# A change to a kernel

A Trainium2 kernel in raw Bass. Each change is traced through the code before it is run; then its result is given, and at the end why.

## The inputs

From the reference program:

~~~python
D_MODEL = 1024
BATCH = 1
SEQ = 512
DEPTH = 2
N_MIXERS = 2
N_A_LAYERS = (DEPTH + 1) // 2
N_B_LAYERS = DEPTH // 2
DIL_CONFIGS = ((128, 1), (512, 4), (2048, 16))
N_GROUPS = len(DIL_CONFIGS)
A_HEADS = 8
A_HEAD_DIM = 128
A_WIDTH = A_HEADS * A_HEAD_DIM
A_QKV_COLS = 3 * N_GROUPS * A_WIDTH
B_HEADS = 8
Q_LORA = 256
KV_LORA = 128
NOPE_DIM = 128
ROPE_DIM = 64
V_DIM = 128
QK_DIM = NOPE_DIM + ROPE_DIM
B_IN_COLS = Q_LORA + KV_LORA + ROPE_DIM
D_FF = 4 * D_MODEL
ROPE_THETA = 10000.0
EPS = 1e-6
Q_BLOCK = 128
NEG_FILL = -1e30
DEPTH_2 = 1
D_MIX = D_MODEL
D_ATTN = D_MIX // 2
D_LRU = D_MIX - D_ATTN
HEAD_DIM = 64
V_DIM_2 = 2 * HEAD_DIM
N_ATTN_HEADS = D_ATTN // V_DIM_2
N_LRU_BLOCKS = 8
LRU_BLOCK = D_LRU // N_LRU_BLOCKS
CONV_WIDTH = 4
CONV_PAD = (CONV_WIDTH // 2, CONV_WIDTH - 1 - CONV_WIDTH // 2)
LRU_C = 8.0
MIX_IN = 3 * D_ATTN + 2 * D_LRU
D_FF_2 = ((8 * D_MODEL // 3 + 127) // 128) * 128
N_SUB = 3
_first_inputs = second_inputs
def setup_inputs(seed=0):
    out = dict(first_inputs(seed))
    for name, value in second_inputs(seed + 1).items():
        if name != "x":
            out[name + "_2"] = value
    return out
def setup_inputs(seed=0):
    import zlib
    import numpy as np
    out = dict(_drawn_inputs(seed))
    spreads = {}
    factors = {'norm_mix': 3.663,
     'a_q_gain': 8.0,
     'a_k_gain': 8.0,
     'b_q_a_gain': 8.0,
     'b_kv_a_gain': 4.324,
     'b_q_gain': 8.0,
     'b_k_gain': 8.0,
     'b_ada_2': 4.08,
     'norm_g_2': 4.033,
     'lru_lambda_2': 25.167,
     'conv_w_2': 5.209,
     'conv_b_2': 8.0,
     'lru_w_gate_2': 5.924,
     'lru_b_gate_2': 8.0}
    for name, (base, spread) in spreads.items():
        noise = np.random.default_rng([zlib.crc32(name.encode()), seed]).standard_normal(out[name].shape)
        drawn = base * np.exp(spread * noise) if base else spread * noise
        out[name] = __import__('jax').numpy.asarray(drawn.astype(out[name].dtype))
    for name, factor in factors.items():
        out[name] = (out[name] * factor).astype(out[name].dtype)
    return out
~~~

## The kernel

This version passes the check below. Parts that the changes do not touch are left out, as marked.

~~~python
from contextlib import ExitStack
import numpy as np
import concourse.bass as bass
from concourse import mybir
F32 = mybir.dt.float32
F32R = mybir.dt.float32r
I32 = mybir.dt.int32
ALU = mybir.AluOpType
ACT = mybir.ActivationFunctionType
AX = mybir.AxisListType
P = 128
T = 512
RES = 4
D = 1024
KT = D // P
# ... lines 16 to 22 left out
FFN_CHUNKS = 4
# ... lines 24 to 31 left out
U_AO = U_A + A_UNITS
U_F0 = U_AO + KT
U_BIN = U_F0 + FFN_CHUNKS * 16
U_BK = U_BIN + 4
U_BV = U_BK + 1
U_BQ = U_BV + 1
U_BO = U_BQ + 3
U_F1 = U_BO + KT
U_S1 = U_F1 + FFN_CHUNKS * 16
U_MI = U_S1 + 2 * 3 * HALF
U_MO = U_MI + 20
U_S2 = U_MO + KT
UNITS = U_S2 + 2 * 3 * HALF
PRE_V = 16
R2 = U_AO
R3 = U_S1
def slot(u):
    if u < R2:
        return u % 3
# ... lines 51 to 56 stand in the diff
def _cols():
    n = 0
    for name, width in (("norm_mix", 16), ("norm_ffn", 16), ("a_q_gain", 3), ("a_k_gain", 3),
                        ("b_q_a_gain", 2), ("b_kv_a_gain", 1), ("b_q_gain", 2), ("b_k_gain", 2),
                        ("b_ada", 72), ("norm_g", 48), ("subln", 1), ("conv_w", 16),
                        ("conv_b", 4), ("gate_b", 16), ("lru_lambda", 8), ("freq", 1), ("eps", 1), ("eps_b", 1),
                        ("one", 1), ("halfpi", 1)):
        COLS[name] = (n, width)
        n += width
    return n
N_COLS = _cols()
def build(nc, stream, x_in, cols_in, crow_in, lam_in, pos_in, ada_in, gate_in, rope_in, consts_in, mask_in, out, stop="all"):
    with ExitStack() as ctx:
# ... lines 70 to 175 left out
        S = {}
        names = ("col_in E_hi E_lo gz mm lo hi raw0 raw1 raw2 raw3 x_in0 x_in1 par_in tab_in msk_in pre_a pre_v pre_p btab gw_in cpos_in out_st "
                 "A_evac A_sq A_sh A_sl A_ms A_ln A_rst A_qn A_rt A_rope A_vt A_V A_S A_pad A_mx A_exp A_p A_T A_pt "
                 "A_PV A_oH A_oL ada0 ada1 ada2 crow_in c_silu AD ADc adp "
                 "BI_ev BI_sq BI_ms BI_ln BI_rst BI_s BI_hi BI_lo B_out B_ea B_ed B_kg B_kq B_kqh B_rot B_t B_rp B_qg B_qs B_ql B_pk "
                 "Q_ms Q_ln Q_rs Q_T Q_rq P_sq P_ms P_ln P_rst P_s P_hi P_lo P_qh B_S B_mx B_nmx B_exp B_pn B_T B_pt B_PV B_oH B_oL "
                 "tb_v tb_x mz M_cv M_hs M_ev M_rot M_c M_qk M_vt M_V M_xc M_g M_sig M_tanh M_exp M_a2 M_m2 M_sqrt M_bx M_h "
                 "M_ge M_th M_gl M_rec M_rh M_rl C_rd C_w C_o")
        for n in names.split():
            S[n] = ctx.enter_context(nc.semaphore(n))
        for n in ("F_r F_s F_hi F_lo F_x Sw_g Sw_s Sw_hi Sw_lo Sw_out Sw_y R_x MO_y N_sq N_ms N_ln N_rst N_s N_hi N_lo "
                  "F_t N_ac Y_ac Y_sq Y_ms Y_ln Y_rst Y_x").split():
            S[n] = ctx.enter_context(nc.semaphore(n))
        CREDIT = {"mm": 3, "lo": 3, "A_mx": 2, "A_T": 2, "A_PV": 1, "A_pt": 2, "A_oL": 1,
                  "AD": 3, "ADc": 1, "F_x": 4, "F_s": 2, "F_lo": 2, "B_oL": 1}
        for n, (m, count) in {"C_S": ("B_S", 32), "C_mx": ("B_mx", 32), "C_nmx": ("B_nmx", 32), "C_exp": ("B_exp", 32),
                              "C_T": ("B_T", 32), "C_pt": ("B_pt", 32), "C_PV": ("B_PV", 32), "C_sq": ("P_sq", 8),
                              "C_ms": ("P_ms", 8), "C_ln": ("P_ln", 8), "C_rst": ("P_rst", 8), "C_s": ("P_s", 16),
                              "C_hi": ("P_hi", 16), "C_lo": ("P_lo", 8)}.items():
            S[n] = S[m]
            CREDIT[n] = count
        def after(name, idx):
            v = idx + 1 + CREDIT.get(name, 0)
            return S[name], (max(v, 0) if isinstance(v, int) else v)
# ... lines 200 to 210 left out
        def b_out(e):
            def ends_unit(f):
                return f in (7, 15, 19, 23, 27)
            if ends_unit(e):
                return after("mm", {7: U_BK, 15: U_BV, 19: U_BQ, 23: U_BQ + 1, 27: U_BQ + 2}[e])
            return after("B_out", sum(not ends_unit(f) for f in range(e)))
        rq = small[:, 8:40]
        def sum_event(nn, last=True):
            return sum(8 if n in (5, 6) else 2 for n in range(nn + last)) - last
# ... lines 220 to 228 left out
        def sw_out(ph, half, o):
            if o == KT - 1:
                return after("mm", (U_S1, U_S2)[ph] + 33 * half + 32)
            return after("Sw_out", (2 * ph + half) * (KT - 1) + o)
        @block.sync
        def _(sp):
# ... lines 235 to 255 left out
            with sp.Fori(1, A_UNITS // 3) as i:
                for j in range(3):
                    load_unit(i * 3 + j, j, 0)
            for u in range(U_AO, U_F0):
                load_unit(u, slot(u), 0)
            def ffn_loads(layer):
                sp.wait_ge(*after(("A_oL", "B_oL")[layer], HEADS - 1))
                sp.dma_start(crow[:], crow_in).then_inc(S["crow_in"], 16)
                if layer == 0:
                    sp.dma_start(b_cos[:], rope_in[2]).then_inc(S["btab"], 16)
                    sp.dma_start(b_sin[:], rope_in[3]).then_inc(S["btab"], 16)
                with sp.Fori(0, FFN_CHUNKS) as i:
                    for j in range(16):
                        load_unit((U_F0, U_F1)[layer] + i * 16 + j, slot((U_F0, U_F1)[layer] + j), 0)
                        if 2 <= j < 2 + ADA_TILES:
                            load_ada((4 * layer + i) * ADA_TILES + j - 2, (j - 2) % 3)
            ffn_loads(0)
            for u in range(U_BIN, U_F1):
                load_unit(u, slot(u), 0)
            ffn_loads(1)
            loop = (UNITS - U_S1) // 3
            with sp.Fori(0, loop) as i:
                for j in range(3):
                    load_unit(U_S1 + i * 3 + j, slot(U_S1 + j), 0)
            for u in range(U_S1 + 3 * loop, UNITS):
                load_unit(u, slot(u), 0)
# ... lines 282 to 313 left out
        def _(pe):
            credits(pe, "mm", "A_T", "A_PV")
# ... lines 316 to 319 left out
            def unit(u, sl, o, xh, xl, ready=None):
                pe.wait_ge(*after("lo", u))
                for k in range(KT):
                    if ready:
                        pe.wait_ge(*ready(k))
                    last = mm3(o, tile_of(w_hi, sl, k), tile_of(w_lo, sl, k), xh[:, k, :], xl[:, k, :], k == 0, k == KT - 1)
                last.then_inc(S["mm"], 1)
            def unit_pair(u, slots, outs, xh, xl, ready):
                pe.wait_ge(*after("lo", u + 1))
                for k in range(KT):
                    pe.wait_ge(*ready(k))
                    for sl, o in zip(slots, outs):
                        last = mm3(o, tile_of(w_hi, sl, k), tile_of(w_lo, sl, k), xh[:, k, :], xl[:, k, :], k == 0, k == KT - 1)
                        if k == KT - 1:
                            last.then_inc(S["mm"], 1)
# ... lines 335 to 347 left out
            def transposes(src, o, n):
                for b in range(n):
                    last = nc.tensor.transpose(o[:, b * P:(b + 1) * P], src[:, b * P:(b + 1) * P], ident[:])
                return last
            def a_post(h, j, par):
                if j == 0:
                    pe.wait_ge(*after("A_V", 3 * h - 1))
                elif j <= 6:
# ... lines 356 to 385 left out
            def a_values(g, r):
# ... lines 387 to 391 left out
                for b in (1, 2):
                    last = nc.tensor.matmul(bank(6, P, r * P), a_v[:, b, r * P:(r + 1) * P], a_pt[:, r, (b + 1) * P:(b + 2) * P],
                                            start=(r == 0 and b == 1), stop=(r == 3 and b == 2), skip_group_check=True)
                if r == 3:
                    out = bank(6).rearrange("p (r i) -> p r i", r=RES)
                    for t in range(4):
                        for c in range(2):
                            u = (t + c) % 4
                            last = nc.tensor.matmul(out[:, :, 32 * t:32 * t + 32], a_v[:, 0, u * P:(u + 1) * P],
                                                    a_pt[:, :, c * P + 32 * t:c * P + 32 * t + 32],
                                                    start=False, stop=(c == 1), skip_group_check=True)
                last.then_inc(S["A_PV"], 1)
# ... lines 404 to 422 left out
            def outward(u0, xh, xl, ready, free, kind, nn):
                pe.wait_ge(*free(1))
                unit_pair(u0, (slot(u0), slot(u0 + 1)), (bank(0), bank(1)), xh, xl, ready)
                for o in range(2, KT):
                    pe.wait_ge(*free(o))
                    unit(u0 + o, slot(u0 + o), bank(o % 4), xh, xl)
                if kind == "Y":
                    collected_sums(kind, nn)
            def ffn(layer, i, first=False, last=False):
                u0 = (U_F0, U_F1)[layer]
                c = 4 * layer + i
                for j in range(16):
                    if first and j in (0, 2):
                        pe.wait_ge(*after("R_x", 8 * layer + 5 + j))
                    if j < 4:
                        pe.wait_ge(*after("F_x", 8 * c + j - 4))
                    elif j < 12:
                        pe.wait_ge(*after("F_s", 8 * c + j - 4))
                    else:
                        pe.wait_ge(*after("F_x", 8 * c + j - 12))
                    sl = slot(u0 + j)
                    if j == 1:
                        unit_pair(u0 + 16 * i, (slot(u0), sl), (bank(0), bank(1)), *FFN_IN[layer], norm_ready(1 + 2 * layer))
                        if first:
                            collected_sums("N", 1 + 2 * layer)
                    elif 2 <= j < 8:
                        unit(u0 + 16 * i + j, sl, bank(j % 4), *FFN_IN[layer])
                    elif j == 9:
                        unit_pair(u0 + 16 * i + 8, (slot(u0 + 8), sl), (bank(0), bank(1)), f_hi, f_lo,
                                  lambda k: after("F_lo", 8 * c + k))
                    elif j >= 10:
                        unit(u0 + 16 * i + j, sl, bank(j % 4), f_hi, f_lo)
                if last and layer == 1:
                    collected_sums("N", 4)
            def swiglu(ph, half):
                u0 = (U_S1, U_S2)[ph] + 33 * half
                c = 2 * ph + half
                for n in range(30):
# ... lines 461 to 463 left out
                    elif e >= 0:
                        pe.wait_ge(*after("Sw_s", HALF * c + e // 2))
                    elif c > 0:
                        pe.wait_ge(*after("Sw_y", 8 * c + e))
                    o = bank(n % 6)
                    if n < 2:
                        if n == 1:
                            unit_pair(u0, (slot(u0), slot(u0 + 1)), (bank(0), bank(1)), h_hi, h_lo, norm_ready((4, 6)[ph]))
                        continue
                    if n < 22:
                        unit(u0 + n, slot(u0 + n), o, h_hi, h_lo)
                        continue
                    d = n - 22
                    for k in range(HALF):
                        w = HALF * d + k
                        u = u0 + 22 + w // KT
# ... lines 480 to 483 left out
                        m = mm3(o, tile_of(w_hi, slot(u), w % KT), tile_of(w_lo, slot(u), w % KT),
                                s_hi[:, k, :], s_lo[:, k, :], k == 0, k == HALF - 1)
                        if w % KT == KT - 1:
                            m.then_inc(S["mm"], 1)
# ... lines 488 to 529 left out
            with pe.Fori(0, 3) as i:
# ... lines 531 to 535 left out
            ffn(0, 0, first=True)
            with pe.Fori(1, FFN_CHUNKS - 1) as i:
                ffn(0, i)
            ffn(0, FFN_CHUNKS - 1, last=True)
            def b_bank_free(e):
                if e < 20:
                    pe.wait_ge(*(after("BI_ev", e) if e < 4 else b_evacuated(e - 4)))
                elif e < 24:
# ... lines 544 to 546 left out
            def b_key_tile(e):
                b_bank_free(e)
                sl = slot(U_BK)
                return mm3(bank(e % 4), tile_of(w_hi, sl, e), tile_of(w_lo, sl, e), b_lh[:, 0, :], b_ll[:, 0, :], True, True)
            def b_value_tile(e):
# ... lines 552 to 554 left out
                whi, wlo = (w[:, slot(U_BV), half * 512:(half + 1) * 512] for w in (w_hi, w_lo))
# ... lines 556 to 559 left out
            def b_query_tile(e):
                b_bank_free(e)
                for k in range(2):
                    u, w = divmod(2 * (e - 16) + k, KT)
                    sl = slot(U_BQ + u)
                    last = mm3(bank(e % 4), tile_of(w_hi, sl, w), tile_of(w_lo, sl, w), b_lh[:, 1 + k, :], b_ll[:, 1 + k, :],
                               k == 0, k == 1)
                return last
# ... lines 568 to 577 left out
            def b_query_sums(g):
# ... lines 579 to 583 left out
                for t in range(4):
                    last = nc.tensor.matmul(o[32 * t:32 * t + 32, :], ones[:, 0:32], b_sqn[:, t, :], start=False, stop=True,
                                            skip_group_check=True)
                last.then_inc(S["Q_ms"], 1)
# ... lines 588 to 593 left out
            unit_pair(U_BIN, (slot(U_BIN), slot(U_BIN + 1)), (bank(0), bank(1)), h_hi, h_lo, norm_ready(2))
            collected_sums("N", 2)
            pe.wait_ge(*after("F_x", 30))
            unit(U_BIN + 2, slot(U_BIN + 2), bank(2), h_hi, h_lo)
# ... lines 598 to 600 left out
            unit(U_BIN + 3, slot(U_BIN + 3), bank(3), h_hi, h_lo)
# ... lines 602 to 617 left out
            for e in range(16, 28):
                if e % 4 == 0:
                    pe.wait_ge(*after("lo", U_BQ + (e - 16) // 4))
# ... lines 621 to 648 left out
            def b_values(m):
# ... lines 650 to 656 left out
                for b in range(RES):
                    last = nc.tensor.matmul(bank(4 + h % 2, P, r * P), b_v[:, b, h * P:(h + 1) * P],
                                            b_pt[:, m % 2, b * P:(b + 1) * P], start=(b == 0), stop=(b == 3))
                last.then_inc(S["B_PV"], 1)
            for m in range(4 * HEADS + 3):
                h, r = divmod(m, 4)
                if m < 4 * HEADS:
                    if r == 0:
                        pe.wait_ge(*after("P_lo", h))
# ... lines 666 to 682 left out
            ffn(1, 0, first=True)
            with pe.Fori(1, FFN_CHUNKS - 1) as i:
                ffn(1, i)
            ffn(1, FFN_CHUNKS - 1, last=True)
# ... lines 687 to 711 left out
            for n in range(20):
                if n == 0:
                    unit_pair(U_MI, (slot(U_MI), slot(U_MI + 1)), (bank(0), bank(1)), h_hi, h_lo, norm_ready(5))
                if n >= 2:
                    pe.wait_ge(*after("M_ev", n - 2))
                    unit(U_MI + n, slot(U_MI + n), bank(n % 2), h_hi, h_lo)
# ... lines 718 to 723 left out
            def c_step(m, scores=True, turn=True, values=True):
                if scores:
# ... lines 726 to 729 left out
                    for s in range(2):
                        half = slice(64 * s, 64 * s + 64)
                        last = nc.tensor.matmul(bank(2 * (m % 2) + s), m_qk[half, hd, r * P:(r + 1) * P], m_qk[half, 4 + hd, :],
                                                start=True, stop=True)
                    last.then_inc(S["C_S"], 1)
# ... lines 735 to 739 left out
                if values:
# ... lines 741 to 746 left out
                    for b in range(RES):
                        last = nc.tensor.matmul(bank(6, P, r * P), m_v[:, hd, b * P:(b + 1) * P],
                                                m_wt[:, (m - 3) % 2, b * P:(b + 1) * P], start=(b == 0), stop=(b == 3))
                    last.then_inc(S["C_PV"], 1)
# ... lines 751 to 762 left out
            outward(U_MO, h_hi, h_lo, mixed, lambda o: after("MO_y", o - 4), "Y", 1)
            x_sums(6)
            swiglu(1, 0)
            swiglu(1, 1)
        @block.scalar
        def _(act):
            A = nc.scalar.activation
            def split(u, u0=None, more=0):
                u0 = u if u0 is None else u0
# ... lines 772 to 778 stand in the diff
                if k >= 2 or nn > 0:
                    act.wait_ge(*after("N_ms", sum_event(nn, False) + k - 2))
                A(sq[:, k % 2, :], src, ACT.Square).then_inc(S["N_sq"], 1)
            def collected_squares(kind, nn, k, src, ready):
                act.wait_ge(*ready)
                if k >= 2:
                    act.wait_ge(*collected(kind, nn, max(k - 2, 1)))
                elif kind == "N" and nn > 0:
                    act.wait_ge(*after("N_ms", sum_event(nn, False) - 1))
                elif nn > 0:
# ... lines 789 to 798 left out
            def norm(nn, free, shift=None):
                act.wait_ge(*after("N_ms", sum_event(nn)))
                inverse_root(bank(7), rst[:, 0, :], D, "N_ln", nn, "N_rst")
                if free is not None:
                    act.wait_ge(*after("mm", free))
# ... lines 804 to 811 left out
            def a_head(h, par, project=True, attend=True, h0=0):
                more = (h - h0) * 3
                for j in range(9):
                    n = 9 * h + j
                    if project:
                        split(U_A + n + 2, U_A + 9 * h0 + j + 2, more)
                        act.wait_ge(*after("mm", U_A + n))
                        if j < 2:
                            act.wait_ge(*after("A_vt", 3 * h - 2 + j))
                        elif j == 6:
# ... lines 822 to 857 left out
            def outward(u0, rx, nn):
                for o in range(KT):
                    split(u0 + o + 2)
# ... lines 861 to 865 left out
            def condition(layer):
                act.wait_ge(S["crow_in"], 16 * (layer + 1))
                A(cexp[:], crow[:], ACT.Exp, scale=-1.0).then_inc(S["c_silu"], 1)
            def ffn(layer, i, first=False, last=False):
                u0 = (U_F0, U_F1)[layer]
                c = 4 * layer + i
                for j in range(16):
                    u = u0 + 16 * i + j
                    if first and j == 2:
                        nn = 1 + 2 * layer
                        act.wait_ge(*after("N_ms", sum_event(nn)))
# ... lines 877 to 883 stand in the diff
                        act.wait_ge(*after("F_s", 8 * c + j - 2))
                        A(f_r[:, j % 2, :], bank(j % 4), ACT.Relu).then_inc(S["F_r"], 1)
                    if 1 <= j < 9:
                        act.wait_ge(*after("F_s", 8 * c + j - 1))
                        if j == 1:
                            act.wait_ge(*after("mm", u0 + 16 * i - 1))
                        A(f_hi[:, j - 1, :], f_s[:, (j - 1) % 2, :], ACT.Copy).then_inc(S["F_hi"], 1)
                    if last and j >= 9:
                        collected_squares("N", 2 + 2 * layer, j - 9, x[:, j - 9, :], after("F_x", 8 * c + j - 9))
                        if layer == 0:
                            gained_high(j - 9, col("norm_mix", 8 + j - 9))
                if last:
                    collected_squares("N", 2 + 2 * layer, 7, x[:, 7, :], after("F_x", 8 * c + 7))
                    if layer == 0:
                        gained_high(7, col("norm_mix", 15))
            def swiglu(ph, half):
                u0 = (U_S1, U_S2)[ph] + 33 * half
                c = 2 * ph + half
                act.preload_act_table_set("silu_and_others")
                for j in range(33):
                    split(u0 + j + 2)
                    if j < 22 and j % 2 == 0:
                        q = HALF * c + j // 2
                        act.wait_ge(*after("mm", u0 + j))
                        act.wait_ge(*after("Sw_s", q - 2))
                        A(s_g[:, q % 2, :], bank(j % 6), ACT.Silu).then_inc(S["Sw_g"], 1)
                    if 2 <= j <= 22 and j % 2 == 0:
                        q = HALF * c + j // 2 - 1
                        act.wait_ge(*after("Sw_s", q))
                        if j == 2 and c > 0:
                            act.wait_ge(*after("mm", u0 - 1))
# ... lines 915 to 946 left out
            def first_evac(j, p, b, free):
                act.wait_ge(*after("mm", U_A + p))
# ... lines 949 to 956 left out
            split(0)
# ... lines 958 to 961 left out
            split(1)
            for k in range(2, KT):
                first_square(k)
            split(2)
            split(3)
            act.wait_ge(*after("N_ms", sum_event(0)))
            inverse_root(bank(7), a_s[:, 0, :], D, "N_ln", 0, "N_rst")
            split(4)
# ... lines 970 to 980 left out
            split(5)
            first_root(0)
            for j in range(2, 6):
                first_evac(j, j + 1, (0, 0, 3, 4, 5, 0)[j], j - 2)
                first_split(j)
                split(j + 4)
                first_root(j - 1)
            split(10)
            first_root(5)
            first_evac(7, 7, 1, 5)
            first_evac(8, 8, 0, 5)
            with act.Fori(0, 3) as i:
                a_head(2 * i + 1, 1, h0=1)
                a_head(2 * i + 2, 0, h0=2)
# ... lines 995 to 1008 stand in the diff
            def b_latent_square(n, src, s, free):
                act.wait_ge(*after("BI_ev", src))
                act.wait_ge(*free)
                A(sq[:, s, :], b_lat[:, src, :], ACT.Square).then_inc(S["BI_sq"], 1)
            def b_latent_high(t):
                act.wait_ge(*after("BI_s", t))
                A(b_lh[:, t, :], nrm[:, t % 2, :], ACT.Copy).then_inc(S["BI_hi"], 1)
            def b_evac(e):
                act.wait_ge(*b_out(e))
                if e < 8:
                    dst = b_kn[:, e, :]
                else:
                    half, tok = divmod(e - 8, 4)
                    dst = b_v[:, tok, half * 512:(half + 1) * 512]
                A(dst, bank(e % 4), ACT.Copy).then_inc(S["B_ea"], 1)
            def b_query_rope(c):
                e = 16 + c
                act.wait_ge(*b_out(e))
                A(b_qr[:, c, :], bank(e % 4), ACT.Copy, scale=col("b_q_gain", 1)).then_inc(S["B_qg"], 1)
                A(b_sqr[:, c, :], bank(e % 4), ACT.Square).then_inc(S["B_qs"], 1)
# ... lines 1029 to 1042 left out
            def b_key_square(h):
                act.wait_ge(*after("B_ea" if h % 2 == 0 else "B_ed", h // 2))
                if h >= 2:
                    act.wait_ge(*after("P_ms", h - 2))
                else:
                    act.wait_ge(*after("BI_ms", 1 + h))
                A(sq[:, h % 2, :], b_kn[:, h, :], ACT.Square).then_inc(S["P_sq"], 1)
# ... lines 1050 to 1054 left out
            def b_key_high(h):
                par = h % 2
                half = slice(64 * par, 64 * par + 64)
                act.wait_ge(*after("P_s", 2 * h))
                if h >= 2:
                    act.wait_ge(*after("B_S", 4 * (h - 2) + 3))
                elif h == 1:
                    act.wait_ge(*after("Q_T", 1))
                A(b_kh[:, par, :], nrm[:, 0, :], ACT.Copy).then_inc(S["P_hi"], 1)
                act.wait_ge(*after("P_s", 2 * h + 1))
# ... lines 1065 to 1074 stand in the diff
            A(b_kr[:], b_lat[:, 1, :], ACT.Copy, scale=col("b_k_gain", 1)).then_inc(S["B_kg"], 1)
            split(U_BK)
            act.wait_ge(*after("BI_ms", 0))
            inverse_root(bank(4), rst[:, 0, :], 128, "BI_ln", 0, "BI_rst")
            b_latent_high(0)
            split(U_BV)
            b_latent_square(1, 2, 0, after("BI_ms", 0))
            b_latent_square(2, 3, 1, after("N_ms", sum_event(2)))
# ... lines 1083 to 1102 stand in the diff
            b_query_nope(1)
            b_key_high(0)
            b_query_nope(2)
            b_query_nope(3)
            b_key_root(1)
            split(U_BO + 1)
            b_query_nope(4)
            b_query_root(0)
            for h in range(5, HEADS):
                b_query_nope(h)
# ... lines 1113 to 1127 left out
            for m in range(4 * HEADS + 2):
# ... lines 1129 to 1132 left out
                    b_exp(m)
                if m == 0:
                    b_query_root(1)
                if r == 0 and 1 <= h and h + 1 < HEADS:
                    b_key_root(h + 1)
                if r == 1 and h + 1 < HEADS:
                    b_key_high(h + 1)
                if r == 2 and h + 2 < HEADS:
                    b_key_square(h + 2)
                if r == 3 and h >= 1:
# ... lines 1143 to 1148 stand in the diff
                ffn(1, i)
            ffn(1, FFN_CHUNKS - 1, last=True)
            def ada_col(sub, kind, k):
                c = 24 * sub + 8 * kind + k
                return ada[:, c:c + 1]
            act.dma_start(c_pos[:], pos_in).then_inc(S["cpos_in"], 16)
            act.wait_ge(*after("adp", 6))
            norm(4, U_S1 - 9, lambda k: ada_col(0, 0, k))
            act.preload_act_table_set("silu_and_others")
            swiglu(0, 0)
# ... lines 1159 to 1164 left out
            def m_evac(n):
                u = U_MI + n
                split(u + 2)
                act.wait_ge(*after("mm", u))
# ... lines 1169 to 1171 left out
                elif n < 8:
# ... lines 1173 to 1248 left out
            act.wait_ge(*after("mm", U_MO - 1))
# ... lines 1250 to 1265 left out
            for o in range(KT):
                split(U_MO + o + 2)
# ... lines 1268 to 1276 left out
        def _(dve):
            V = nc.vector
            credits(dve, "A_mx", "A_oL", "AD", "ADc", "F_x", "F_s", "F_lo", "B_oL")
            def norm(nn, gain, shift=None, src=None):
                def low(k):
                    dve.wait_ge(*after("N_hi", 8 * nn + k))
                    if shift is None:
                        V.tensor_tensor(h_lo[:, k, :], nrm[:, k % 2, :], f32(h_hi[:, k, :]), ALU.subtract).then_inc(S["N_lo"], 1)
                    else:
                        V.scalar_tensor_tensor(out=h_lo[:, k, :], in0=nrm[:, k % 2, :], scalar=shift(k), in1=f32(h_hi[:, k, :]),
                                               op0=ALU.add, op1=ALU.subtract).then_inc(S["N_lo"], 1)
                dve.wait_ge(*after("N_rst", nn))
                for k in range(KT):
# ... lines 1290 to 1293 left out
                    if k >= 1:
                        low(k - 1)
                low(7)
# ... lines 1297 to 1305 left out
            def low(u, sl):
                dve.wait_ge(*after("hi", u))
                V.tensor_tensor(w_lo[:, sl, :], raw[:, sl, :], f32(w_hi[:, sl, :]), ALU.subtract).then_inc(S["lo"], 1)
# ... lines 1309 to 1318 left out
            def first_scaled(p, out, src, r):
                dve.wait_ge(*after("mm", U_A + p))
# ... lines 1321 to 1334 left out
            low(0, 0)
# ... lines 1336 to 1338 left out
            low(1, 1)
            for k in range(2, 7):
                collect("N", 0, k)
            low(2, 2)
            low(3, 0)
# ... lines 1344 to 1347 left out
            dve.wait_ge(*after("N_rst", 0))
# ... lines 1349 to 1353 left out
            low(4, 1)
# ... lines 1355 to 1361 left out
            def a_rope(h, j, par):
# ... lines 1363 to 1373 left out
                if not isinstance(h, int) or h >= 2:
# ... lines 1375 to 1384 left out
            def a_value(h, j):
                dve.wait_ge(*after("A_vt", 3 * h + j - 6))
                if not isinstance(h, int) or h >= 1:
                    dve.wait_ge(*after("A_PV", 4 * h - 1))
                V.tensor_copy(a_v[:, j - 6, :], bank(7)).then_inc(S["A_V"], 1)
            def a_head(h, par, project=True, attend=True):
                g = h - 1
                for j in range(9):
# ... lines 1393 to 1408 left out
                    if project:
                        low(9 * h + j + 2, (j + 2) % 3)
# ... lines 1411 to 1426 left out
            low(5, 2)
# ... lines 1428 to 1430 left out
            for j in range(2, 6):
                a_square_low(0, j)
                low(j + 4, (j + 4) % 3)
                a_rope(0, j - 1, 0)
            low(10, 1)
# ... lines 1436 to 1438 left out
            with dve.Fori(0, 3) as i:
# ... lines 1440 to 1443 left out
            def outward(u0, nn):
                for o in range(KT):
                    low(u0 + o + 2, slot(u0 + o + 2))
# ... lines 1447 to 1449 left out
                        gained_low(nn, o - 1, col("norm_ffn", 4 * (nn - 1) + o - 1), FFN_IN[nn // 2])
                    dve.wait_ge(*after("mm", u0 + o))
                    V.tensor_tensor(x[:, o, :], x[:, o, :], bank(o % 4), ALU.add).then_inc(S["R_x"], 1)
                gained_low(nn, 7, col("norm_ffn", 4 * (nn - 1) + 7), FFN_IN[nn // 2])
            def condition(layer):
                dve.wait_ge(*after("c_silu", 4 * layer))
                V.tensor_scalar(cexp[:], cexp[:], 1.0, None, ALU.add).then_inc(S["c_silu"], 1)
                dve.wait_ge(*after("c_silu", 4 * layer + 1))
                V.reciprocal(cexp[:], cexp[:]).then_inc(S["c_silu"], 1)
# ... lines 1459 to 1470 stand in the diff
                        V.tensor_tensor(f_s[:, j % 2, :], f_r[:, j % 2, :], bank(j % 4), ALU.mult).then_inc(S["F_s"], 1)
                    if 1 <= j < 9:
                        dve.wait_ge(*after("F_hi", 8 * c + j - 1))
                        V.tensor_tensor(f_lo[:, j - 1, :], f_s[:, (j - 1) % 2, :], f32(f_hi[:, j - 1, :]), ALU.subtract) \
                         .then_inc(S["F_lo"], 1)
                    if j < ADA_TILES:
                        dve.wait_ge(S[f"ada{j % 3}"], 16 * (3 * c + j // 3 + 1))
                        if j == 0:
                            dve.wait_ge(*after("ADc", c - 1))
                        V.tensor_tensor_reduce(out=ada_raw[:, j % 3, :], in0=ada_raw[:, j % 3, :], in1=crow[:], scale=1.0, scalar=0.0,
                                               op0=ALU.mult, op1=ALU.add, accum_out=small[:, j:j + 1]).then_inc(S["AD"], 1)
                    if j == 10:
                        dve.wait_ge(*after("AD", ADA_TILES * c + ADA_TILES - 1))
                        V.tensor_copy(ada[:, bass.ds(ADA_TILES * c, ADA_TILES)], small[:, 0:ADA_TILES]).then_inc(S["ADc"], 1)
                    if last and j >= 10:
                        collect("N", 2 + 2 * layer, j - 9)
                    if last and j >= 9 and layer == 0:
                        gained_low(2, j - 9, col("norm_mix", 8 + j - 9))
                    if j >= 8:
                        dve.wait_ge(*after("mm", u))
                        o = j - 8
                        down = bank(j % 4)
                        if j == 8:
                            dve.wait_ge(*after("N_rst", 1 + 2 * layer))
                        dve.wait_ge(*after("F_x", 8 * c + o - 1))
                        V.tensor_tensor(nrm[:, 1, :], down, rst[:, 1, :], ALU.mult).then_inc(S["F_t"], 1)
                        dve.wait_ge(*after("F_t", 8 * c + o))
                        V.tensor_tensor(x[:, o, :], x[:, o, :], nrm[:, 1, :], ALU.add).then_inc(S["F_x"], 1)
# ... lines 1499 to 1509 stand in the diff
            link(V.reciprocal(w_, w_))
            dve.wait_ge(*after("pre_a", 3))
            link(V.tensor_tensor(w_, w_, small[:, 16:24], ALU.mult))
            link(V.tensor_tensor(w_, w_, z_, ALU.add))
            link(V.tensor_tensor(w_, w_, e_, ALU.mult))
            link(V.tensor_scalar(z_, lam, -1.0, 0.0, ALU.mult, ALU.max))
            link(V.tensor_tensor(u_, w_, z_, ALU.add))
            link(V.tensor_scalar(w_, u_, 8.0, None, ALU.mult))
            link(V.tensor_scalar(z_, u_, -8.0, None, ALU.mult))
            dve.wait_ge(*after("pre_a", 0))
            link(V.tensor_tensor(small[:, 57:58], small[:, 15:16], small[:, 14:15], ALU.subtract))
# ... lines 1521 to 1530 stand in the diff
            def b_latent_scaled(t):
                dve.wait_ge(*after("BI_rst", min(t, 1)))
                gain, src = (col("b_kv_a_gain"), 0) if t == 0 else (col("b_q_a_gain", t - 1), t + 1)
                V.scalar_tensor_tensor(out=nrm[:, t % 2, :], in0=b_lat[:, src, :], scalar=gain, in1=rst[:, min(t, 1), :],
                                       op0=ALU.mult, op1=ALU.mult).then_inc(S["BI_s"], 1)
            def b_latent_low(t):
                dve.wait_ge(*after("BI_hi", t))
                V.tensor_tensor(b_ll[:, t, :], nrm[:, t % 2, :], f32(b_lh[:, t, :]), ALU.subtract).then_inc(S["BI_lo"], 1)
            def b_evac(e):
                dve.wait_ge(*b_out(e))
                if e < 8:
                    dst = b_kn[:, e, :]
                else:
                    half, tok = divmod(e - 8, 4)
                    dst = b_v[:, tok, half * 512:(half + 1) * 512]
                V.tensor_copy(dst, bank(e % 4)).then_inc(S["B_ed"], 1)
            def b_rope(n):
                dst = b_qr[:, n - 1, :] if n else b_kr[:]
                dve.wait_ge(*after("B_rot", n))
                dve.wait_ge(*(after("B_rp", n - 1) if n else after("B_kq", 0)))
                V.tensor_tensor(b_tmp[:], bank(7), b_sin[:], ALU.mult).then_inc(S["B_t"], 1)
                V.tensor_tensor(dst, dst, b_cos[:], ALU.mult).then_inc(S["B_t"], 1)
                dve.wait_ge(*after("B_t", 2 * n + 1))
                V.tensor_tensor(dst, dst, b_tmp[:], ALU.add).then_inc(S["B_rp"], 1)
            def b_query_low(h):
                dve.wait_ge(*after("B_qs", 4 + h))
                V.tensor_tensor(h_lo[:, h, :], bank((20 + h) % 4), f32(h_hi[:, h, :]), ALU.subtract).then_inc(S["B_ql"], 1)
            def b_query_scale(g):
                dve.wait_ge(*after("Q_T", g))
                V.tensor_copy(rq[:, 16 * g:16 * g + 16].rearrange("p (t r) -> p t r", r=RES),
                              bank(7).rearrange("p (r t d) -> p t r d", r=RES, t=4)[:, :, :, 0]).then_inc(S["Q_rq"], 1)
            def b_key_scaled(h):
                dve.wait_ge(*after("P_rst", h))
                if h:
                    dve.wait_ge(*after("P_lo", h - 1))
                V.scalar_tensor_tensor(out=nrm[:, 0, :], in0=b_kn[:, h, :], scalar=small[:, 60:61], in1=rst[:, h % 2, :],
                                       op0=ALU.mult, op1=ALU.mult).then_inc(S["P_s"], 1)
                V.tensor_tensor(nrm[:, 1, :], b_kr[:], rst[:, h % 2, :], ALU.mult).then_inc(S["P_s"], 1)
            def b_key_low(h):
                par = h % 2
                half, other = (slice(64 * p, 64 * p + 64) for p in (par, 1 - par))
                if h >= 2:
                    dve.wait_ge(*after("B_S", 4 * (h - 2) + 3))
                dve.wait_ge(*after("P_hi", 2 * h))
                V.tensor_tensor(b_kl[:, par, :], nrm[:, 0, :], f32(b_kh[:, par, :]), ALU.subtract)
                dve.wait_ge(*after("P_hi", 2 * h + 1))
                V.tensor_tensor(b_krl[:, par, :], nrm[:, 1, :], f32(b_krh[:, par, :]), ALU.subtract)
                dve.wait_ge(*after("P_qh", h))
# ... lines 1579 to 1587 stand in the diff
            V.tensor_tensor(b_krq[64:128, :], b_tmp[64:128, :], f32(b_krq[64:128, :]), ALU.subtract).then_inc(S["B_kq"], 1)
            low(U_BK, slot(U_BK))
            b_latent_scaled(0)
            b_latent_low(0)
            b_latent(2)
            low(U_BV, slot(U_BV))
            V.tensor_tensor(small[:, 60:61], col("b_q_gain", 0), col("b_k_gain", 0), ALU.mult)
            V.memset(pick[0:64, 0:32], 1.0)
            V.memset(pick[0:64, 32:64], 0.0)
            V.memset(pick[64:128, 0:32], 0.0)
            V.memset(pick[64:128, 32:64], 1.0).then_inc(S["B_pk"], 1)
            b_latent(3)
            for e in range(1, 8, 2):
                b_evac(e)
            low(U_BQ, slot(U_BQ))
# ... lines 1603 to 1614 stand in the diff
                b_rope(1 + c)
            b_query_low(0)
            b_query_low(1)
            b_rope(4)
            b_key_low(0)
            low(U_BO, slot(U_BO))
            for h in range(2, 5):
                b_query_low(h)
            b_key_scaled(1)
            low(U_BO + 1, slot(U_BO + 1))
# ... lines 1625 to 1648 left out
                if m:
                    b_probs(m - 1)
                if m == 1:
                    b_query_scale(1)
                if r == 1 and 1 <= h and h + 1 < HEADS:
                    b_key_scaled(h + 1)
                if r == 2 and h + 1 < HEADS:
                    b_key_low(h + 1)
                if r == 3 and h >= 1:
                    b_output(h - 1)
# ... lines 1659 to 1668 stand in the diff
            def gains(n):
                c = COLS["norm_g"][0] + 8 * n
                return cols[:, c:c + 8]
            dve.wait_ge(*after("ADc", 7))
            V.tensor_tensor(ada[:], ada[:], cols[:, COLS["b_ada"][0]:COLS["b_ada"][0] + 72], ALU.add).then_inc(S["adp"], 1)
            dve.wait_ge(*after("adp", 0))
            for sub in range(3):
                V.scalar_tensor_tensor(out=ada_cols(sub, 1), in0=ada_cols(sub, 1), scalar=1.0, in1=gains(2 * sub),
                                       op0=ALU.add, op1=ALU.mult).then_inc(S["adp"], 1)
                V.scalar_tensor_tensor(out=ada_cols(sub, 2), in0=ada_cols(sub, 2), scalar=(0.5, 1.0, 0.5)[sub],
# ... lines 1679 to 1705 left out
            def swiglu(ph, half):
                c = 2 * ph + half
                u0 = (U_S1, U_S2)[ph] + 33 * half
# ... lines 1709 to 1711 left out
                ready = u0 + 2
                def lows(end):
                    nonlocal ready
                    while ready < min(end, UNITS):
                        low(ready, slot(ready))
                        ready += 1
                for jj in range(HALF):
                    q = HALF * c + jj
                    lows(u0 + 2 * jj + 3)
# ... lines 1721 to 1725 left out
                    dve.wait_ge(*after("mm", u0 + 2 * jj + 1))
# ... lines 1727 to 1731 left out
                    lows(u0 + 2 * jj + 4)
                product_low(HALF * c + HALF - 1, HALF - 1)
                for d in range(KT):
                    lows(min(u0 + 25 + (HALF * d + HALF - 1) // KT, u0 + 35))
# ... lines 1736 to 1803 left out
            for n in range(20):
                low(U_MI + n + 2, slot(U_MI + n + 2))
# ... lines 1806 to 1867 left out
            for o in range(KT):
                low(U_MO + o + 2, slot(U_MO + o + 2))
                if o >= 2:
                    collect("Y", 1, o - 1)
                dve.wait_ge(*after("mm", U_MO + o))
# ... lines 1873 to 1922 left out
def kernel(**inputs):
# ... lines 1924 to 1932 left out
    def ffn_units(w1, w2):
        up, down = units_by_column(w1), tiles(w2)
        for c in range(FFN_CHUNKS):
# ... lines 1936 to 2002 left out
~~~

## The check

Each version is built for the chip and then run in the instruction-level simulator with its race detector on. The run must end, and the outputs must be finite and agree with the reference within bounds. A version can fail by a data race, a semaphore race, a deadlock, NaN or inf, wrong values, a read of memory that it has not written, or a refusal by the build. The simulator fills memory that was never written with NaN and refuses most reads of bytes that still belong to an earlier tile. The race detector takes semaphore waits and drains, with what follows from them, as order. Queue order serves between TensorE's matmuls and transposes, except in the row-tile case below; on another engine it does not order a compute instruction's write after an earlier compute instruction's read, whatever the distance. It also counts as data races, when nothing orders them, two engines on one PSUM bank and 32-partition quadrant, reads included; two matmuls from different row tiles of one tiling mode into one bank and quadrant; and two Pool instructions in which different Q7 cores both read or both write the same 16 partitions, the cores being counted from each operand's start partition. A wait on an engine's compute instruction covers its earlier compute instructions. Most reads of SBUF or PSUM bytes last written under another tensor's name are refused, padding included.

## Change 1, to the kernel above

~~~diff
--- before.py
+++ after.py
@@ -51,6 +51,8 @@
     if u < R3:
         return (u - R2) % 4
     return ((R3 - R2) % 4 + (u - R3) % 3) % 4
+def slot_before(u):
+    return max((v for v in range(u) if slot(v) == slot(u)), default=u - 4)
 def slot_use(u):
     return sum(slot(v) == slot(u) for v in range(u))
 COLS = {}
@@ -772,7 +774,7 @@
                 if u0 >= UNITS:
                     return
                 act.wait_ge(S[f"raw{slot(u0)}"], 16 * (slot_use(u0) + more + 1))
-                act.wait_ge(*after("mm", u - 3))
+                act.wait_ge(*after("mm", slot_before(u) if isinstance(u, int) else u - 3))
                 A(w_hi[:, slot(u0), :], raw[:, slot(u0), :], ACT.Copy).then_inc(S["hi"], 1)
             def squares(nn, k, src, ready):
                 act.wait_ge(*ready)
@@ -877,7 +879,7 @@
                         inverse_root(bank(7), rst[:, 1, :], D, "N_ln", nn, "N_rst", -1.0)
                     if last:
                         split(u + 2)
-                    else:
+                    elif not (first and j < 2):
                         split(u + 2, u0 + j + 2, 4 * i)
                     if j < 8:
                         act.wait_ge(*after("mm", u))
@@ -995,14 +997,16 @@
             a_head(7, 1, h0=7)
             a_head(8, 0, project=False)
             outward(U_AO, ("R_x", 0), 1)
+            split(U_F0 + 2)
+            split(U_F0 + 3)
             condition(0)
             lam = COLS["lru_lambda"][0]
             A(small[:, 16:24], cols[:, lam:lam + 8], ACT.Abs).then_inc(S["pre_a"], 1)
             act.wait_ge(*after("pre_a", 1))
             A(small[:, 24:32], small[:, 16:24], ACT.Exp, scale=-1.0).then_inc(S["pre_a"], 1)
+            ffn(0, 0, first=True)
             act.wait_ge(*after("pre_v", 1))
             A(small[:, 16:24], small[:, 32:40], ACT.Ln).then_inc(S["pre_a"], 1)
-            ffn(0, 0, first=True)
             with act.Fori(1, FFN_CHUNKS - 1) as i:
                 ffn(0, i)
             ffn(0, FFN_CHUNKS - 1, last=True)
@@ -1065,10 +1069,10 @@
                 A(b_krh[:, par, :], nrm[:, 1, :], ACT.Copy).then_inc(S["P_hi"], 1)
                 act.wait_ge(*after("B_rp", 1 + h // 2))
                 A(b_qs[half, par, :], b_qr[half, h // 2, :], ACT.Copy).then_inc(S["P_qh"], 1)
+            split(U_BIN + 2)
+            split(U_BIN + 3)
             act.wait_ge(*after("N_ms", sum_event(2)))
             inverse_root(bank(7), rst[:, 1, :], D, "N_ln", 2, "N_rst")
-            split(U_BIN + 2)
-            split(U_BIN + 3)
             b_latent_square(0, 0, 0, after("N_ms", sum_event(2)))
             act.wait_ge(*after("BI_ev", 1))
             A(b_krq[:], b_lat[:, 1, :], ACT.Square).then_inc(S["B_kqh"], 1)
@@ -1083,20 +1087,20 @@
             split(U_BQ)
             for e in range(0, 8, 2):
                 b_evac(e)
+            b_key_square(0)
             act.wait_ge(*after("BI_ms", 2))
             inverse_root(bank(5), rst[:, 1, :], 256, "BI_ln", 1, "BI_rst")
-            b_key_square(0)
-            split(U_BQ + 1)
+            b_evac(8)
             b_latent_high(1)
             b_latent_high(2)
-            for e in range(8, 16, 2):
-                b_evac(e)
+            b_evac(10)
+            b_evac(12)
+            split(U_BQ + 1)
+            b_evac(14)
             split(U_BQ + 2)
             b_key_square(1)
-            for c in range(2):
-                b_query_rope(c)
             b_key_root(0)
-            for c in range(2, 4):
+            for c in range(4):
                 b_query_rope(c)
             split(U_BO)
             b_query_nope(0)
@@ -1143,6 +1147,8 @@
                     b_output(h - 1)
             b_output(7)
             outward(U_BO, ("R_x", 8), 3)
+            split(U_F1 + 2)
+            split(U_F1 + 3)
             condition(1)
             ffn(1, 0, first=True)
             with act.Fori(1, FFN_CHUNKS - 1) as i:
@@ -1459,12 +1465,13 @@
                 dve.wait_ge(*after("c_silu", 4 * layer + 2))
                 V.tensor_tensor(crow[:], crow[:], cexp[:], ALU.mult).then_inc(S["c_silu"], 1)
                 dve.wait_ge(*after("c_silu", 4 * layer + 3))
-            def ffn(layer, i, last=False):
+            def ffn(layer, i, first=False, last=False):
                 u0 = (U_F0, U_F1)[layer]
                 c = 4 * layer + i
                 for j in range(16):
                     u = u0 + 16 * i + j
-                    low(u + 2, slot(u + 2) if last else slot(u0 + j + 2))
+                    if not (first and j < 2):
+                        low(u + 2, slot(u + 2) if last else slot(u0 + j + 2))
                     if j < 8:
                         dve.wait_ge(*after("F_r", 8 * c + j))
                         dve.wait_ge(*after("F_lo", 8 * c + j - 2))
@@ -1499,11 +1506,16 @@
                 if last and layer == 0:
                     gained_low(2, 7, col("norm_mix", 15))
             outward(U_AO, 1)
+            low(U_F0 + 2, slot(U_F0 + 2))
+            low(U_F0 + 3, slot(U_F0 + 3))
             condition(0)
             e_, u_, w_, z_ = small[:, 24:32], small[:, 32:40], small[:, 40:48], small[:, 48:56]
             lam = cols[:, COLS["lru_lambda"][0]:COLS["lru_lambda"][0] + 8]
             dve.wait_ge(*after("pre_a", 2))
             link(V.tensor_scalar(u_, e_, 1.0, None, ALU.add))
+            ffn(0, 0, first=True)
+            with dve.Fori(1, FFN_CHUNKS - 1) as i:
+                ffn(0, i)
             link(V.tensor_scalar(w_, u_, -1.0, None, ALU.add))
             link(V.tensor_scalar(z_, w_, 0.0, None, ALU.is_equal))
             link(V.tensor_tensor(w_, w_, z_, ALU.add))
@@ -1521,10 +1533,7 @@
             link(V.tensor_scalar(small[:, 56:57], small[:, 57:58], -LAMBDA_INIT, None, ALU.add))
             link(V.tensor_scalar(small[:, 58:59], col("subln"), 1.0 - LAMBDA_INIT, None, ALU.mult))
             assert pre[0] == PRE_V
-            with dve.Fori(0, FFN_CHUNKS - 1) as i:
-                ffn(0, i)
-            ffn(0, FFN_CHUNKS - 1, True)
-            dve.wait_ge(*after("N_rst", 2))
+            ffn(0, FFN_CHUNKS - 1, last=True)
             def b_latent(o):
                 dve.wait_ge(*after("mm", U_BIN + o))
                 V.tensor_tensor(b_lat[:, o, :], bank(o), rst[:, 1, :], ALU.mult).then_inc(S["BI_ev"], 1)
@@ -1579,9 +1588,10 @@
                 V.tensor_tensor(b_qs[other, par, :], b_qr[half, h // 2, :], f32(b_qs[half, par, :]), ALU.subtract) \
                  .then_inc(S["P_lo"], 1)
             low(U_BIN + 2, slot(U_BIN + 2))
+            low(U_BIN + 3, slot(U_BIN + 3))
+            dve.wait_ge(*after("N_rst", 2))
             b_latent(0)
             b_latent(1)
-            low(U_BIN + 3, slot(U_BIN + 3))
             dve.wait_ge(*after("B_kqh", 0))
             V.tensor_tensor(b_tmp[64:128, :], b_lat[64:128, 1, :], b_lat[64:128, 1, :], ALU.mult).then_inc(S["B_kqh"], 1)
             dve.wait_ge(*after("B_kqh", 1))
@@ -1603,12 +1613,14 @@
             dve.wait_ge(S["btab"], 32)
             b_latent_scaled(1)
             b_latent_scaled(2)
+            b_evac(9)
+            b_evac(11)
             b_latent_low(1)
             b_latent_low(2)
+            b_evac(13)
+            b_evac(15)
             b_rope(0)
             low(U_BQ + 1, slot(U_BQ + 1))
-            for e in range(9, 16, 2):
-                b_evac(e)
             low(U_BQ + 2, slot(U_BQ + 2))
             b_key_scaled(0)
             for c in range(3):
@@ -1659,10 +1671,13 @@
             b_probs(4 * HEADS - 1)
             b_output(7)
             outward(U_BO, 3)
+            low(U_F1 + 2, slot(U_F1 + 2))
+            low(U_F1 + 3, slot(U_F1 + 3))
             condition(1)
-            with dve.Fori(0, FFN_CHUNKS - 1) as i:
+            ffn(1, 0, first=True)
+            with dve.Fori(1, FFN_CHUNKS - 1) as i:
                 ffn(1, i)
-            ffn(1, FFN_CHUNKS - 1, True)
+            ffn(1, FFN_CHUNKS - 1, last=True)
             def ada_cols(sub, kind):
                 c = 24 * sub + 8 * kind
                 return ada[:, c:c + 8]
~~~

### Trace

1. Hunks in order.
- `slot_before(u)`: new helper, the latest earlier unit in the same weight slot, else `u - 4`.
- `split`: integer units wait `mm` of `slot_before(u)`, symbolic ones still `u - 3`. Touches `w_hi`, `raw`, `hi`.
- ACT `ffn`: no split for j 0 and 1 when `first`.
- ACT, layer 0: splits of `U_F0+2` and `U_F0+3` before `condition(0)`; the `Ln` (pre_a 3) goes behind `ffn(0, 0)`.
- ACT `U_BIN+2`, `U_BIN+3` splits before `N_ms`.
- ACT latent phase: `b_key_square(0)`, evacs 8 to 14, `split(U_BQ+1)` and `b_key_root(0)` reordered (`sq`, `nrm`, `rst`, banks 0 to 3).
- ACT, layer 1: splits of `U_F1+2` and `U_F1+3` before `condition(1)`.
- DVE `ffn`: `first` parameter, lows skipped for j 0 and 1.
- DVE, layer 0: two lows early; FFN chunks 0 to 2 inside the `pre_v` chain, chunk 3 after it; the `N_rst` 2 wait leaves.
- DVE: `low(U_BIN+3)` and the `N_rst` wait before `b_latent(0)`.
- DVE: evacs 9 to 15 placed around `b_latent_low` and before `b_rope(0)`.
- DVE, layer 1: the same early lows, first chunk unrolled.

2. Slot arithmetic. The A section has 9 units for each of 8 heads; with U_A = 0 and A_UNITS = 72, U_AO = 72, U_F0 = 80, U_BIN = 144, U_BK = 148, U_BV = 149, U_BQ = 150, U_BO = 153, U_F1 = 161, U_S1 = 225. Units below 72 use u % 3, so `slot_before` is u-3. Unit 72 gives 69, 73 gives 70, 74 gives 71. Unit 75 is the first user of slot 3 and takes the default, 71. Unit 76 gives 72. A middle unit, 100, gives 96. At 225, (225-72) % 4 = 1: 225 gives 221, 226 gives 222, 227 gives 223, 228 gives 225. Units 0 to 2 give -4 to -2, values 0 to 2 against a credit of 3. Units 0 to 2 and 75 apart, every integer wait names the last reader of the overwritten slot.

3. Does a later `w_lo` write lose cover? `low` waits `hi` of its unit, which follows the ACT wait on that slot's `mm`. It closes. Whether slot 3 shares bytes with an attention buffer depends on the omitted allocations.

4. Did the stricter `u - 3` guard something else? `f_hi` is rewritten behind `act.wait_ge(*after("mm", u0 + 16 * i - 1))`, before j=1's copy. In the last chunk `gained_high` starts at j=9, after the Relu waits up to `mm` of j=7, so upward matmuls are finished. These guards are explicit.

5. Early FFN splits. Outward ends with unit 81 split and lowered. Then come 82 (waits mm 78) and 83 (waits mm 79). PE needs only outward banks and earlier weights for 78 and 79, and DVE finishes its outward adds before `low(82)`. In `ffn` j=0 and j=1 skip, and j=2 takes 84, waiting mm 80. `hi` and `lo` stay in unit order. The symbolic loop starts at i=1 with `more` = 4 and the last chunk uses real slots. SP issues load 82 before the first ada load, and 83 before any ada load that needs a new credit. Layer 1 has the same shape: 163 waits 159, 164 waits 160. No cycle.

6. Does the moved `Ln` close a cycle? Fifteen links are printed from `u_` through 58:59 and `PRE_V` is 16, so one precedes them and `u_` has index 1. DVE writes `u_` into small 32:40, then runs `ffn(0, 0)`. ACT runs `ffn(0, 0)`, waits pre_v 1 and issues `Ln`. DVE waits pre_a 3 only after chunk 2, so both sides progress.

7. Do chunks overwrite the suspended scalars? `b_ada` has 72 columns over 8 chunks, so ADA_TILES = 9 and the accumulators use small 0:9. The chain holds 14:16 and 16:56. `Ln` writes 16:24 after `Exp` read it: DVE waited pre_a 2 before pre_v 1, which orders it. `u_` is rewritten only after pre_a 3. `rq` (8:40) is written after the chain. It closes.

8. The unrolled DVE chunk: c=0 gives `ADc` -1, value 1, against credit 1; `F_x` -1, value 4, against 4; `F_lo` -2, value 1, against 2. All hold. The loop then covers i=1 and 2, and the last call i=3.

9. B entry. 146 waits mm 142 and 147 waits mm 143, both from the last FFN chunk. DVE lowers both, then waits `N_rst` 2, before `b_latent(0)` reads `rst[:, 1, :]`. Nothing in between reads that value.

10. Latent phase, cycles. ACT: evacs 0 to 6, square 0 (BI_ms 1), BI_ms 2, root, evac 8, highs 1 and 2, evacs 10 and 12. DVE: scaled 1 and 2, evacs 9 and 11, lows 1 and 2, evacs 13 and 15. Tile 9 needs evac 5, tile 11 needs evac 7, tile 12 needs evac 8, which ACT places before its highs. Highs need `BI_s`, issued before evac 9. `B_ea` and `B_ed` keep their index order, so `b_evacuated` keeps its meaning. The printed waits show no cycle.

11. `b_key_root(0)` now precedes `b_query_rope(0)`. Could PE hold P_ms 0 behind tile 20? Tile 20 shares bank 0 with tile 16, whose release needs `b_query_rope(0)`; P_ms 0 after tile 20 would hang. The old ACT order ran the root before ropes 2 and 3 only. PE's place for P_ms 0 is among the omitted lines.

12. `nrm` reuse: `b_key_scaled(0)` overwrites what `b_latent_low(1)` and `(2)` read on DVE. Queue order does not cover this write after read. It waits P_rst 0. Formerly ACT had also waited `b_out(16)`, whose matmuls use `b_ll`. Now cover must come through PE before P_ms 0: a query tile, or evac 13's `B_ed` at tile 17, which follows both lows. A P_ms 0 after tile 16 has it; one among the value tiles might not. The deciding lines are left out.

13. `b_kr` is written by `b_rope(0)` and read by `b_key_scaled(0)`, with `low(U_BQ+1)` and `low(U_BQ+2)` between. The Trainium skill's vector engine page says the drain alone does not make a same-engine read-after-write safe, but measured that one intervening DVE op removes the stale read. Two large ones stand here. `sq[:, 0, :]` at square 0 keeps its BI_ms 1 wait, and `sq[:, 1, :]` at square 1 its BI_ms 2 wait.

14. Weighing. Slot waits, the split `pre` chain and the early lows close on printed lines. The riskiest new order is `b_key_root(0)` ahead of the query ropes, with the `nrm` rewrite behind it; it holds if P_ms 0 lies between tiles 16 and 19, closed there by the tile waits and `dve.wait_ge(*after("P_rst", h))`. No printed line shows a failure. The forecast is a pass; a data race on `nrm` or a hang at tile 20 remains the alternative.

Verdict before the run: it passes the check (chance of passing: 66 in 100).

### Result

The version failed with a data race.

~~~text
RaceCondition: Single-core race (core 0)
READ(b_kr_90) without proper synchronization with prior op WRITE(b_kr_90) which is DVE instruction #954, but this READ is only synchronized with DVE instructions through #953.
Prior Instruction I-15996 : DVE TensorTensor wait:S[B_t]>=2 out=[dt.float32@b_kr_90_set:[[512, 128], [1, 512]]] in=[dt.float32@b_kr_90_set:[[512, 128], [1, 512]], dt.float32@b_tmp_97_set:[[512, 128], [1, 512]]] op=AluOpType.add  update:S[B_rp]++1
[cut]
~~~

## Trying a fix

The message names a read of `b_kr` after DVE instruction #954, the `B_rp` add of `b_rope(0)`; its `B_t` wait covers only through #953. Both fit the next reader, `b_key_scaled(0)`, on the same engine, which waits `P_rst` 0 alone. Step 13 saw this pair, but trusted the two lows between; the detector needs a wait. Before the change evacs 9 to 15 followed `b_rope(0)`, and ACT took `b_query_rope(0)`, behind `b_out(16)`, before `b_key_root(0)`; the evacuations likely carried cover through PE. The change puts the evacs ahead of `b_rope(0)` and the root ahead of the ropes. The repair must supply `B_rp` 0 before head 0's scaling. That also covers the earlier `nrm` readers of step 12. `b_rope(1)` already waits it, and later heads wait `P_lo`.

~~~diff
--- before.py
+++ after.py
@@ -1573,4 +1573,6 @@
                 if h:
                     dve.wait_ge(*after("P_lo", h - 1))
+                else:
+                    dve.wait_ge(*after("B_rp", 0))
                 V.scalar_tensor_tensor(out=nrm[:, 0, :], in0=b_kn[:, h, :], scalar=small[:, 60:61], in1=rst[:, h % 2, :],
                                        op0=ALU.mult, op1=ALU.mult).then_inc(S["P_s"], 1)
~~~

`B_rp` has no credit, so index 0 asks for 1, which only the add of `b_rope(0)` supplies, earlier in the same queue. The wait cannot close a cycle. It covers that add and the older DVE reads of `nrm` before head 0 overwrites them. No semaphore count changes. What remains is a later fault that this race hid, in the reordered query phase or the layer 1 entry; the printed waits there close. Chance of passing: 85 in 100.

The patched version passed the check.

The patched version passed, which confirms a missing order before head 0's read of `b_kr`; it was not run on a chip. The patch cures the fault with one wait, adding no further order, and undoes no part of the change. The try's account of the old cover guessed at left-out PE lines, marked likely.

## Why change 1 failed

The check decides: it takes semaphore waits and drains as order, and lets queue order serve between TensorE's matmuls and transposes, the row-tile case apart, but not between two compute instructions of another engine. Before the change, `b_query_rope(1)` preceded the root on ACT; its tile 17 likely waited for evac 13, then behind `b_rope(0)` on DVE. The Trainium skill's vector page measured that one intervening DVE op removes the stale read. Three stand here, the two lows and the `nrm[:, 0, :]` product, so likely only the checker objects (not run on a chip).

The trace in hindsight. Step 13 went wrong. It found the exact pair, "`b_kr` is written by `b_rope(0)` and read by `b_key_scaled(0)`", then closed it with the chip measurement on intervening ops. Asking which wait before the read covers `B_rp` 0 would have left `P_rst` 0 alone, whose likely old carriers had been moved.

Step 12 left the `nrm` overwrite open and said that "cover must come through PE". That is false: `dve.wait_ge(*after("B_t", 2 * n + 1))` in `b_rope(0)` covers both latent lows, which come earlier on DVE, so the deciding line was printed. That suspicion was no fault in the failing version. The hang of step 11 is not in the patched version, which keeps the same order. Step 7 omitted small 56:59 from the chain's columns, harmlessly. Step 14's "it holds if P_ms 0 lies between tiles 16 and 19" is false: the waits of these tiles reach evacs no later than 15, and the DVE ones now come before `b_rope(0)`.

To carry over. When work that waits or signals is moved across a write, trace each later read of that write, on the same engine too, to a wait or drain that covers it; among compute instructions queue order serves only between TensorE's matmuls and transposes, and not between different row tiles of one tiling mode in one bank and quadrant. Intervening DVE ops may protect the chip but do not satisfy this race detector.
